# Transformer network with mixers, feed-forward, sparse attention and mixture of experts

A Trainium2 kernel in Tile, and a series of changes to it. Each change is traced through the code, then its result is given.

The kernel carries 512 tokens of width 1024 through mixer and feed-forward layers, then through layers of sparse attention and routed experts, using Python loops that are unrolled at build time plus one device loop in `overflow`. The streamed weights arrive by DMA through `Stream` and are split into a high and a low part, and `mm3` adds three matmul products of such parts in PSUM. A `Lane` gives each strand of work its own tags, so `L.P()`, `L.w()` and `L.s()` take PSUM and SBUF tiles from a fixed number of slots per tag. `merge` and `pipeline` interleave the strands in code order. Data dependencies between the instructions that touch a tile, and the release of its slot after the last access, order the engines.

## The inputs

The reference program's inputs, by name, type and shape:

~~~text
x: float32 [1, 512, 1024]
positions: int32 [1, 512]
ln_in_g: float32 [1024]
ln_in_b: float32 [1024]
w_in: float32 [2, 1024, 2496]
w_sc_conv: float32 [2, 3, 256]
w_gla_a_up: float32 [2, 2, 16, 128]
b_gla_a: float32 [2, 2, 128]
g_gla_head: float32 [2, 256]
g_mla_q: float32 [2, 256]
w_mla_uq: float32 [2, 256, 384]
g_mla_kv: float32 [2, 128]
w_mla_ukv: float32 [2, 128, 512]
w_cfm_dw: float32 [2, 31, 256]
g_cfm_ln: float32 [2, 256]
b_cfm_ln: float32 [2, 256]
g_branch: float32 [2, 1024]
w_out: float32 [2, 1024, 1024]
ln1_g: float32 [2, 1024]
ln1_b: float32 [2, 1024]
w_ffn_up: float32 [2, 1024, 5632]
w_ffn_dw: float32 [2, 3, 5632]
w_ffn_down: float32 [2, 2816, 1024]
ln2_g: float32 [2, 1024]
ln2_b: float32 [2, 1024]
mem_2: float32 [1, 256, 1024]
positions_2: int32 [1, 512]
w_in_2: float32 [2, 1024, 6216]
b_in_2: float32 [2, 6216]
pool_w_2: float32 [2, 4, 128, 128]
pool_scale_2: float32 [2, 512]
w_mem_kv_2: float32 [2, 1024, 1024]
w_br_2: float32 [2, 3, 512, 1024]
w_out_2: float32 [2, 1024, 1024]
ln1_g_2: float32 [2, 1024]
ln1_b_2: float32 [2, 1024]
w_router_2: float32 [1024, 16]
router_bias_2: float32 [16]
w1_2: float32 [2, 16, 1024, 512]
w3_2: float32 [2, 16, 1024, 512]
w2_2: float32 [2, 16, 512, 1024]
ln2_g_2: float32 [2, 1024]
ln2_b_2: float32 [2, 1024]
~~~

## The kernel

This version passes the check below. Parts that the changes do not touch are left out, as marked.

~~~python
import itertools
import math
from contextlib import ExitStack, contextmanager
import numpy as np
import concourse.bass as bass
import concourse.tile as tile
from concourse import mybir
from concourse.bass import ds
F32 = mybir.dt.float32
FR = mybir.dt.float32r
I32 = mybir.dt.int32
U8 = mybir.dt.uint8
AF = mybir.ActivationFunctionType
OP = mybir.AluOpType
AX = mybir.AxisListType
PSUM = bass.MemoryType.PSUM
DRAM = bass.MemoryType.DRAM
S = 512
D = 1024
NT = 4
EPS = 1e-5
ALPHA = math.sqrt(2.0)
FF = 2816
FT = 22
FFN_PARTS = (6, 4, 4, 4, 4)
NE = 16
NEG = -1.0e30
WIDE = 4
EXTRA = 8
# ... lines 30 to 36 left out
def tok_units(w, c, kp):
    blk = w[kp * 256:(kp + 1) * 256, c * 512:(c + 1) * 512]
    return blk.reshape(2, 128, 512).transpose(1, 0, 2).reshape(128, 1024)
def stack(units):
    return np.stack(units)
def cols(v):
    return v.reshape(-1, 128).T
def rng(a, n):
    return list(range(a, a + n))
def layout(i):
    A = {}
# ... lines 48 to 168 left out
def shape_constants():
# ... lines 170 to 183 left out
    r[64:96, 0] = np.tile(inv1, 2)
    r[96:, 0] = np.tile(inv1, 2)
# ... lines 186 to 188 left out
    r[:, 3] = np.tile(inv2, 4)
    r[:, 4] = math.pi / 2
    r[:, 5] = np.tile(np.repeat(np.float32([-1, 1]), 32), 2)
# ... lines 192 to 201 left out
    return c
def merge(*chains):
    live = [[g, float(total), 0.0] for g, total in chains]
    while live:
        for c in sorted(live, key=lambda c: c[2] / c[1]):
            try:
                cost = next(c[0])
            except StopIteration:
                live.remove(c)
                break
            if cost is not None:
                c[2] += cost
                break
def pipeline(n, *stages):
    k = len(stages)
    for step in range(n + k - 1):
        for s in reversed(range(k)):
            if 0 <= step - s < n:
                stages[s](step - s)
        yield 1.0
class Lane:
    def __init__(self, net, name, ps=0, w=0, v=0):
        self.net, self.name, self.np, self.nw, self.nv = net, name, ps, w, v
        self.pp, self.ps = net.pp, net.ps
    def tile(self, shape, dt, tag, bufs):
        net = self.net
        return self.pp.tile(list(shape), dt, tag=self.name + tag, bufs=bufs, name=net.nm(self.name + tag))
    def P(self, shape=(128, 512), bufs=None):
        net = self.net
        return self.ps.tile(list(shape), F32, tag=self.name + "P", bufs=bufs or self.np, name=net.nm(self.name + "P"))
    def w(self, shape=(128, 512), dt=F32):
        return self.tile(shape, dt, "w", self.nw)
    def v(self, shape=(128, 256), dt=F32):
        return self.tile(shape, dt, "v", self.nv)
    def s(self, shape, dt=F32):
        n = int(np.prod(shape[1:]))
        return self.tile(shape, dt, *(("s16", 12) if n <= 16 else ("s64", 4)))
    def d(self):
        return self.tile((128, 128), F32, "d", 2)
class Net:
    def __init__(self, tc, A, out, ctx, dump=None):
        self.tc, self.nc, self.A, self.out, self.ctx = tc, tc.nc, A, out, ctx
        self.dump = (lambda n, a: dump(self, n, a)) if dump else (lambda *a: None)
        P = lambda name, bufs, **k: ctx.enter_context(tc.tile_pool(name=name, bufs=bufs, **k))
# ... lines 246 to 254 left out
        self.ones = self.cst.tile([128, 128], F32, name="ones")
        nc.vector.memset(self.ones, 1.0)
        self.rc = self.const("rconst", 8)
        self.mhalf = self.cst.tile([128, 4], F32, name="mhalf")
        nc.vector.memset(self.mhalf, -0.5)
    @contextmanager
    def part(self, name):
        outer = getattr(self, "pp", None)
        with self.tc.tile_pool(name=name, bufs=1, reuse_waits="tile") as self.pp:
# ... lines 264 to 266 left out
    def phase(self, name):
        with self.part(name), self.tc.tile_pool(name=name + "_ps", bufs=1, space=PSUM, reuse_waits="tile") as self.ps:
            yield
    def const(self, name, w, pool=None):
        t = (pool or self.cst).tile([128, w], F32, name="c_" + name)
        self.nc.sync.dma_start(t, self.A[name])
        return t
    def nm(self, s):
        self.n += 1
        return f"{s}_{self.n}"
    def g8(self, dt=F32, shape=(128, 4, 512)):
        return self.g8p.tile(list(shape), dt, tag="g8", name=self.nm("g"))
    def new_h(self):
        a, b = self.g8(shape=(128, 2, D)), self.g8(shape=(128, 2, D))
        self.h = [a[:, 0], a[:, 1], b[:, 0], b[:, 1]]
    def row(self, L, name, n):
# ... lines 283 to 285 left out
        return t
    def mm3(self, ps, a, b, start, stop):
        mm = self.nc.tensor.matmul
        mm(ps, a[0], b[0], start=start, stop=False)
        mm(ps, a[0], b[1], start=False, stop=False)
        mm(ps, a[1], b[0], start=False, stop=stop)
    def split(self, hi, lo, src):
        self.nc.scalar.copy(hi, src)
        self.nc.vector.tensor_tensor(out=lo, in0=src, in1=hi.bitcast(F32), op=OP.subtract)
# ... lines 295 to 317 left out
    def stream(self, name):
        return Stream(self, self.A[name])
    def ln_rows(self, i):
        gb = self.g8(shape=(128, 2, D))
        src = self.A["ln_rows"]
        self.nc.sync.dma_start(gb, bass.AP(tensor=src.tensor, offset=src.offset + 2 * i * D,
                                           ap=[[0, 128], [1, 2 * D]]))
        return gb
    def new_x(self):
        return [self.g8(FR) for _ in range(2)], [self.g8(FR) for _ in range(2)]
    def ln_norm(self, L, t, gb, spill=None):
        nc = self.nc
        z = self.h[t]
        st = L.s([128, 2, 6])
        for c in range(2):
            nc.vector.bn_stats(st[:, c, :], z[:, c * 512:(c + 1) * 512])
        mv = L.s([128, 2])
        nc.vector.bn_aggr(mv, st)
        r = self.rsqrt(L, mv[:, 1:2], 1)
        nm = L.s([128, 1])
        nc.vector.scalar_tensor_tensor(nm, mv[:, 0:1], -1.0, r, op0=OP.mult, op1=OP.mult)
        for c in range(2):
            cs = slice(c * 512, c * 512 + 512)
            tmp = L.w()
            if c == 1:
                nc.scalar.activation(tmp, z[:, cs], AF.Identity, bias=nm, scale=r)
                nc.vector.tensor_tensor(out=tmp, in0=tmp, in1=gb[:, 0, cs], op=OP.mult)
                nc.gpsimd.tensor_tensor(out=z[:, cs], in0=tmp, in1=gb[:, 1, cs], op=OP.add)
            else:
                nc.vector.scalar_tensor_tensor(tmp, z[:, cs], mv[:, 0:1], gb[:, 0, cs], op0=OP.subtract, op1=OP.mult)
                nc.vector.scalar_tensor_tensor(z[:, cs], tmp, r, gb[:, 1, cs], op0=OP.mult, op1=OP.add)
        if spill is not None:
            nc.scalar.dma_start(out=spill[t * 128:(t + 1) * 128, :], in_=z)
    def to_feat(self, L, t, x):
        nc = self.nc
        z = self.h[t]
        c = slice(t * 128, (t + 1) * 128)
        for half in range(2):
            ps = L.P((128, 4, 128))
            for j in range(4):
                k = half * 4 + j
                nc.tensor.transpose(ps[:, j, :], z[:, k * 128:(k + 1) * 128], self.ident)
            self.split(x[0][half][:, :, c], x[1][half][:, :, c], ps)
# ... lines 361 to 364 left out
    def leave(self, t, x):
        h = list(self.h)
        def turn(L):
            keep, self.h = self.h, h
            self.to_feat(L, t, x)
            self.h = keep
        self.late.append(turn)
    def xk(self, x, k, c=slice(None)):
        return x[0][k // 4][:, k % 4, c], x[1][k // 4][:, k % 4, c]
    def fm(self, L, u, x):
# ... lines 375 to 388 left out
    def tokmaj(self, L, st, x, use):
        us = [st.next() for _ in range(4)]
        for t in range(NT):
# ... lines 392 to 397 left out
            yield 1
    def tokpart(self, L, st, lhs, kt, first):
        for c in range(2):
            ps = [L.P() for _ in range(NT)]
# ... lines 402 to 408 left out
            for t in range(NT):
                self.add_h(t, c, ps[t], first)
    def tokfinal(self, L, st, lhs, kt, first, done, turn=None):
        us = [[st.next() for _ in range(kt // 2)] for _ in range(2)]
        for t in range(NT):
            for c in range(2):
                ps = L.P()
                for k in range(kt):
                    u = us[c][k // 2]
                    self.mm3(ps, lhs(k, t), tuple(a[:, (k % 2) * 512:(k % 2 + 1) * 512] for a in u),
                             k == 0, k == kt - 1)
                self.add_h(t, c, ps, first)
            done(t)
            if turn is not None and t > 1:
                turn(t - 2)
# ... lines 424 to 436 left out
    def feat_rsqrt(self, L, sq, n):
        nc = self.nc
        r = self.feat_r(L, sq, n)
        R = L.P()
# ... lines 441 to 477 left out
    def start(self, plain=False):
        with self.phase("start"):
            L = Lane(self, "L", ps=4, w=6)
# ... lines 481 to 486 left out
            self.hd = self.dram.tile([S, D], F32, name=self.nm("hd"))
# ... lines 488 to 497 left out
    def reload(self):
        self.new_h()
        for t in range(NT):
            self.nc.sync.dma_start(self.h[t], self.hd[t * 128:(t + 1) * 128, :])
    def block1_consts(self):
        nc = self.nc
        with self.phase("c1"):
            L = Lane(self, "L", w=8)
            t = self.g8(F32, (128, 7, 128))
            nc.sync.dma_start(t, self.A["gmask"])
            self.gmask = self.blk.tile([128, 7, 128], U8, name="gmask")
            nc.vector.tensor_copy(self.gmask, t)
            self.trig = self.blk.tile([128, S], F32, name="trig1")
            self.angles(L, "pos", 0, 1, 2, self.trig)
    def mixers(self, l, x):
        with self.phase(f"mix{l}"):
            return self.mixers_(l, x)
    def mixers_(self, l, x):
        nc = self.nc
        ve, ac = nc.vector, nc.scalar
        A = Lane(self, "A", ps=2)
        G = Lane(self, "G", ps=2, w=5, v=11)
        M = Lane(self, "M", ps=2, w=7, v=5)
        C = Lane(self, "C", w=4)
        C.P = A.P
        LN = Lane(self, "N", w=2)
        LN.P = G.P
        V = self.pp.tile([128, 85], F32, tag="vec", bufs=1, name=self.nm("vec"))
# ... lines 526 to 531 left out
        wu = self.pp.tile([32, 256], F32, tag="wu", bufs=1, name=self.nm("wu"))
# ... lines 533 to 573 left out
        def pad():
            return self.pp.tile([128, S + 30], F32, tag="pad", bufs=3, name=self.nm("pad"))
# ... lines 576 to 615 left out
        def convolutions():
            yield from projections()
            y = branch(0)
            rs[0] = self.feat_r(C, [self.square(C, a) for a in ya], 256)
            for c in range(2):
                self.put(y[:, c], y[:, 2 + c], ya[c], g_br[:, c:c + 1])
            yield 1
            u = []
            for c in range(2):
                acc = self.pp.tile([128, S], F32, tag="cacc", bufs=2, name=self.nm("cacc"))
                ve.tensor_scalar(acc, ubs[c][:, 0:S], w_dw[:, 31 * c:31 * c + 1], None, op0=OP.mult)
                for j in range(1, 31):
                    ve.scalar_tensor_tensor(acc, ubs[c][:, j:j + S], w_dw[:, 31 * c + j:31 * c + j + 1], acc,
                                            op0=OP.mult, op1=OP.add)
                    if j % 10 == 0:
                        yield 0.5
                u.append(acc)
            P = C.P()
            for c in range(2):
                nc.tensor.matmul(P, self.ones, u[c], start=c == 0, stop=c == 1)
            sq = []
            for c in range(2):
                ve.scalar_tensor_tensor(u[c], P, -1.0 / 256, u[c], op0=OP.mult, op1=OP.add)
                sq.append(self.square(C, u[c]))
            yield 1
            R = self.feat_rsqrt(C, sq, 256)
            y = branch(3)
            for c in range(2):
                ve.scalar_tensor_tensor(u[c], u[c], g_cl[:, c:c + 1], R, op0=OP.mult, op1=OP.mult)
                ve.tensor_scalar(u[c], u[c], b_cl[:, c:c + 1], None, op0=OP.add)
                th = C.w()
                ac.activation(th, u[c], AF.Tanh, scale=0.5)
                ve.scalar_tensor_tensor(u[c], th, 1.0, u[c], op0=OP.add, op1=OP.mult)
                ve.tensor_scalar(u[c], u[c], 0.5, None, op0=OP.mult)
                self.put(y[:, c], y[:, 2 + c], u[c], g_br[:, 6 + c:7 + c])
            yield 1
            rs[3] = self.feat_r(C, [self.square(C, a) for a in u], 256)
            yield 1
            self.reload()
            for t in range(NT):
                ac.activation(self.h[t], self.h[t], AF.Copy, scale=ALPHA)
            us = [[ost.next() for _ in range(2)] for _ in range(2)]
            for t in range(NT):
                self.out_part(A, us, t, (0, 3), ys, lambda i: rs[i][:, t:t + 1])
                yield 5.2
            ready.add("out")
        def linear():
            ATd, far = yield from self.gla_scores(G, q, k, dec)
            while "values" not in ready:
                yield None
            ss = []
            for t in range(NT):
                yield from self.gla_out(G, t, ATd, far, gv, gm)
                q2, sq = G.v(), G.s([128, 1])
                ac.activation(q2, gm[t], AF.Square, accum_out=sq)
                rs[1, t] = self.rsqrt(G, sq, 1, scale=1.0 / 256)
            y = branch(1)
            for t in range(NT):
                ps = G.P((128, 2, 128))
                for c in range(2):
                    nc.tensor.transpose(ps[:, c], gm[t][:, c * 128:(c + 1) * 128], self.ident)
                ts = slice(t * 128, t * 128 + 128)
                for c in range(2):
                    self.put(y[:, c, ts], y[:, 2 + c, ts], ps[:, c], g_br[:, 2 + c:3 + c])
                yield 0.5
            ready.add("linear")
        def attended(t, O):
            y = ys[2] if t else branch(2)
            ts = slice(t * 128, t * 128 + 128)
            sq = M.v((128, 2, 128))
            ac.activation(sq, O, AF.Square)
            ps = M.P((128, 1))
            for c in range(2):
                nc.tensor.matmul(ps, sq[:, c], self.ones[:, 0:1], start=c == 0, stop=c == 1)
            rs[2, t] = self.rsqrt(M, ps, 1, scale=1.0 / 256)
            for c in range(2):
                self.put(y[:, c, ts], y[:, 2 + c, ts], O[:, c], g_br[:, 4 + c:5 + c])
            ready.add(("attention", t))
        def output():
            while "out" not in ready:
                yield None
            us = [[ost.next() for _ in range(2)] for _ in range(2)]
            gb.append(self.ln_rows(1 + 2 * l))
            for t in range(NT):
                while "linear" not in ready or ("attention", t) not in ready:
                    yield None
                self.out_part(A, us, t, (1, 2), ys, lambda i: rs[i, t])
                self.ln_norm(LN, t, gb[0])
                if t == 0:
                    nx.append(self.new_x())
                else:
                    self.to_feat(LN, t - 1, nx[0])
                yield 5.2
            self.leave(3, nx[0])
        ost = self.stream(f"wout{l}")
        merge((linear(), 52), (self.mla(M, wm, cq, ckv, kr, g_q, g_kv, attended), 48), (convolutions(), 105),
              (output(), 20))
        return nx[0]
    def out_part(self, L, us, t, pair, ys, r):
        for c in range(2):
            z = self.h[t][:, c * 512:(c + 1) * 512]
            for i, b in enumerate(pair):
                ps = L.P()
                for k in range(2):
                    lhs = tuple(ys[b][:, j + k, t * 128:(t + 1) * 128] for j in (0, 2))
                    self.mm3(ps, lhs, tuple(a[:, k * 512:(k + 1) * 512] for a in us[c][i]), k == 0, k == 1)
                self.nc.vector.scalar_tensor_tensor(z, ps, r(b), z, op0=OP.mult, op1=OP.add)
    def put(self, hi, lo, src, g):
        self.nc.scalar.activation(hi, src, AF.Copy, scale=g)
        self.nc.vector.scalar_tensor_tensor(lo, src, g, hi.bitcast(F32), op0=OP.mult, op1=OP.subtract)
    def gla_scores(self, L, q, k, dec):
        nc = self.nc
        ve, ac, po = nc.vector, nc.scalar, nc.gpsimd
        T = 1.0 / 16.0
        fs_bp = self.g8()
        FP, BS, FS, BP = dec[:, 0], dec[:, 1], fs_bp[:, 0], fs_bp[:, 1]
        FP2, BS2 = dec[:, 2], dec[:, 3]
        FS2, BP2 = fs_bp[:, 2], fs_bp[:, 3]
        ATd = self.g8()
        hw = lambda a, m: a.rearrange("p (n h m) -> p n h m", h=2, m=m)
        def diag(Q, K, lv):
            for h in range(4):
                ps = L.P((128, NT, 128))
                r = slice(32 * h, 32 * h + 32)
                for t in range(NT):
                    nc.tensor.matmul(ps[:, t, :], K[r, t * 128:(t + 1) * 128], Q[r, t * 128:(t + 1) * 128],
                                     start=True, stop=True, tile_position=(32 * h, 0))
                dst = ATd[:, h, :].rearrange("p (t x) -> p t x", t=NT)
                if lv is None:
                    ac.copy(dst, ps)
                else:
                    ve.copy_predicated(dst, self.gmask[:, lv:lv + 1, :].to_broadcast([128, NT, 128]), ps)
# ... lines 748 to 751 left out
        while m < S:
            if m < 128:
                Q, K = L.w(), L.w()
            else:
# ... lines 756 to 758 left out
                Q, K = qk[:, 2 * i], qk[:, 2 * i + 1]
# ... lines 760 to 768 left out
            else:
                K = k
# ... lines 771 to 800 left out
    def gla_out(self, L, t, ATd, far, gv, gm):
# ... lines 802 to 806 left out
        for h in range(4):
            r = slice(32 * h, 32 * h + 32)
            ps = L.P((128, 384))
            for i, s in enumerate(ss_t):
                _, Q, K = far[min(i, 1)]
# ... lines 812 to 841 left out
    def mla(self, L, wm, cq, ckv, kr, g_q, g_kv, attended):
        nc = self.nc
        ve, ac = nc.vector, nc.scalar
        R = self.feat_rsqrt(L, [self.square(L, a) for a in cq], 256)
# ... lines 846 to 848 left out
        R = self.feat_rsqrt(L, [self.square(L, ckv)], 128)
        ve.scalar_tensor_tensor(ckv, ckv, g_kv, R, op0=OP.mult, op1=OP.mult)
        yield 1
        Q, K = self.g8(), self.g8()
        T = self.trig
        v = []
        for t in range(NT):
            ps = L.P((128, 256))
            nc.tensor.matmul(ps, ckv[:, t * 128:(t + 1) * 128], wm[:, 1, 256:512], start=True, stop=True)
            vt = L.v()
            ac.copy(vt, ps)
            v.append(vt)
        yield 1
        def queries(h):
            ps = L.P()
            for k in range(2):
                o = (2 * h + k) * 128
                nc.tensor.matmul(ps, wm[:, 0, o:o + 128], cq[k], start=k == 0, stop=k == 1)
            ac.copy(Q[0:64, h], ps[0:64])
            tmp = L.w()
            ve.tensor_tensor(out=Q[64:96, h], in0=ps[64:96], in1=T[64:96], op=OP.mult)
            ve.tensor_tensor(out=tmp[64:96], in0=ps[96:128], in1=T[96:128], op=OP.mult)
            ve.tensor_tensor(out=Q[64:96, h], in0=Q[64:96, h], in1=tmp[64:96], op=OP.add)
        def keys(h):
            ps = L.P()
            nc.tensor.matmul(ps, wm[:, 1, h * 64:h * 64 + 128], ckv, start=True, stop=True)
            for j in range(2):
                ac.copy(K[0:64, h + j], ps[64 * j:64 * j + 64])
                nc.gpsimd.tensor_copy(K[64:96, h + j], kr[64:96])
        for h in (0, 2):
            keys(h)
# ... lines 880 to 883 left out
        PP, PT, O = {}, {}, {}
        def scores(i):
            t, h = divmod(i, 4)
            ps = L.P()
            nc.tensor.matmul(ps, Q[0:96, h, t * 128:(t + 1) * 128], K[0:96, h], start=True, stop=True)
            PP[i] = L.w()
            mx = L.s([128, 1])
            ve.reduce_max(out=mx, in_=ps, axis=AX.X)
            r = self.softmax(L, ps, mx, 96 ** -0.5, PP[i])
            ve.tensor_scalar(PP[i], PP[i], r, None, op0=OP.mult)
        def turn(i):
            pt = self.ps.tile([128, 4, 128], F32, tag="T", bufs=1, name=self.nm("T"))
            for j in range(4):
                nc.tensor.transpose(pt[:, j, :], PP[i][:, j * 128:(j + 1) * 128], self.ident)
            PT[i] = L.w((128, 4, 128))
            ac.copy(PT[i], pt)
        def attend(i):
            t, h = divmod(i, 4)
            if h == 0:
                O[t] = self.ps.tile([128, 2, 128], F32, tag="O", bufs=1, name=self.nm("O"))
            o = O[t][64 * (h % 2):64 * (h % 2) + 64, h // 2]
            for j in range(4):
                nc.tensor.matmul(o, v[j][:, h * 64:(h + 1) * 64], PT[i][:, j, :], start=j == 0, stop=j == 3,
                                 tile_position=(0, 64 * (h % 2)))
            if h == 3:
                attended(t, O[t])
        for _ in pipeline(16, scores, turn, attend):
            yield 2.2
    def ffn(self, l, x):
        with self.phase(f"ffn{l}"):
            return self.ffn_(l, x)
    def ffn_(self, l, x):
        nc = self.nc
        ve, ac = nc.vector, nc.scalar
        A = Lane(self, "A", ps=4, w=8)
        B = Lane(self, "B", ps=4, w=3)
        V = self.pp.tile([128, 132], F32, tag="vec", bufs=1, name=self.nm("vec"))
# ... lines 921 to 924 left out
        for part, n in enumerate(FFN_PARTS):
            hid = []
            for m in range(m0, m0 + n):
# ... lines 928 to 948 left out
                self.split(hid[-1][0], hid[-1][1], th)
            lhs = lambda k, t: tuple(a[:, t * 128:(t + 1) * 128] for a in hid[k])
            if part < len(FFN_PARTS) - 1:
                self.tokpart(B, dn, lhs, n, part == 0)
            else:
                gb = self.ln_rows(2 + 2 * l)
                nx = self.new_x()
                self.hd = self.dram.tile([S, D], F32, name=self.nm("hd"))
                self.tokfinal(B, dn, lhs, n, False, lambda t: self.ln_norm(B, t, gb, self.hd),
                              lambda t: self.to_feat(B, t, nx))
                for t in (2, 3):
                    self.leave(t, nx)
            m0 += n
        return nx
    def block2_consts(self):
        nc = self.nc
        with self.phase("c2"):
            L = Lane(self, "L", w=8)
# ... lines 967 to 969 left out
            self.tri, self.one_r = (self.blk.tile([128, 128], FR, name=n) for n in ("tri_r", "one_r"))
# ... lines 971 to 976 left out
            self.wr = [self.blk.tile([128, 8, 16], FR, name=f"wr{i}") for i in range(2)]
            self.split(self.wr[0], self.wr[1], wr.rearrange("p (k e) -> p k e", k=8))
            self.rb = self.blk.tile([128, 16], F32, name="rb")
            src = self.A["rbias"]
            nc.sync.dma_start(self.rb, bass.AP(tensor=src.tensor, offset=src.offset, ap=[[0, 128], [1, 16]]))
            self.rank = self.blk.tile([128, 2, 4], F32, name="rank")
            for j in range(2):
                nc.vector.tensor_scalar(self.rank[:, j], self.iota[:, 0:4], float(j - 3), None, op0=OP.add)
            self.ahead = [self.blk.tile([128, 16, 4 + i], F32, name=f"ahead{i}") for i in (1, 2, 3)]
            for a in self.ahead:
                nc.vector.memset(a, 0.0)
            self.dp1 = self.blk.tile([128, 8], F32, name="dp1")
            for j in range(8):
                nc.vector.tensor_scalar(self.dp1[:, j:j + 1], self.rc[:, 6:7], float(128 * j + 1), None, op0=OP.add)
            self.cos2 = self.blk.tile([128, S], F32, name="cos2")
            self.sin2 = self.blk.tile([128, S], F32, name="sin2")
            self.angles(L, "pos2", 3, 4, None, self.cos2)
            self.angles(L, "pos2", 3, None, 5, self.sin2)
            self.xd = self.dram.tile([S, D], F32, name="xd")
            self.yd = self.dram.tile([2 * S, D], F32, name="yd")
# ... lines 997 to 1009 left out
    def mixing_(self, l, x):
        nc = self.nc
        ve, ac = nc.vector, nc.scalar
        A = Lane(self, "A", ps=2)
        B = Lane(self, "B", ps=1, w=6)
        I = Lane(self, "I", ps=3, w=4)
        I.Ps = I.P
        V = self.pp.tile([128, 49], F32, tag="vec", bufs=1, name=self.nm("vec"))
        nc.sync.dma_start(V, self.A[f"xvec{l}"])
        bias = lambda i: V[:, i:i + 1]
        hb = self.pp.tile([128, 24], F32, tag="hb", bufs=1, name=self.nm("hb"))
        ve.tensor_scalar(hb, V[:, 21:45], 0.5, None, op0=OP.mult)
        kept = lambda tag, n=512: self.pp.tile([128, n], F32, tag=tag, bufs=1, name=self.nm(tag))
# ... lines 1023 to 1040 left out
        iw = self.pp.tile([128, NT, 8], F32, tag="iw", bufs=1, name=self.nm("iw"))
# ... lines 1042 to 1063 left out
        with self.part(f"xmem{l}"):
            H = Lane(self, "H", w=4, v=6)
            H.P = I.P
            merge((self.index(I, iq, ik2, iw, mb), 8), (projections(), 12),
                  (self.memory(H, kv, queries, bm), 18))
        acc = [self.g8(), self.g8()]
        bst, gst = self.stream(f"wbr{l}"), self.stream(f"xgate{l}")
        bd = [self.pp.tile([128, NT, S], FR, tag="bd%d" % i, bufs=1, name=self.nm("bd")) for i in range(2)]
        qk = {}
        def heads():
            for j in range(4):
                q, k = (self.pp.tile([128, S], F32, tag=n, bufs=2, name=self.nm(n)) for n in "qk")
# ... lines 1076 to 1080 left out
        def gates(n, br, out=None):
            for m in range(8):
# ... lines 1083 to 1089 left out
                for k in range(4):
                    self.mm3(ps, tuple(a[:, o + k * 128:o + (k + 1) * 128] for a in u),
                             (br[0][:, k], br[1][:, k]), k == 0, k == 3)
                a = acc[m // 4][:, m % 4]
                if n == 0:
                    ve.scalar_tensor_tensor(a, th, 1.0, ps, op0=OP.add, op1=OP.mult)
                else:
# ... lines 1097 to 1099 left out
                    else:
                        ve.tensor_tensor(out=th, in0=a, in1=th, op=OP.add)
                        hi, lo = self.xk(out, m)
                        ac.activation(hi, th, AF.Copy, scale=0.5)
                        ve.scalar_tensor_tensor(lo, th, 0.5, hi.bitcast(F32), op0=OP.mult, op1=OP.subtract)
                yield 1
        def early():
            yield from gates(0, bm)
            yield from gates(1, bp)
        with self.part(f"xatt{l}"):
            merge((heads(), 7), (self.attention(I, qk, v, mb, bd), 34), (early(), 16))
        m = self.new_x()
        merge((gates(2, bd, m), 1))
        return m
    def merged(self, l, m, logits):
        nc = self.nc
        A = Lane(self, "A", ps=3)
        N = Lane(self, "N", ps=3, w=4)
        R = Lane(self, "R", ps=2)
        self.reload()
        ost = self.stream(f"xwout{l}")
        gb = self.ln_rows(5 + 2 * l)
        lhs = lambda k0: (lambda k, t: self.xk(m, k0 + k, slice(t * 128, t * 128 + 128)))
        self.tokfinal(A, ost, lhs(0), 4, True, lambda t: None)
        x = self.new_x()
        low = R.P((NE, S))
        lg = R.P((128, NT, NE))
        def router(t):
            c = slice(t * 128, t * 128 + 128)
            for k in range(8):
                self.mm3(low[:, c], (self.wr[0][:, k], self.wr[1][:, k]), self.xk(x, k, c), k == 0, k == 7)
            sb = N.tile((NE, 128), F32, "low", 2)
            nc.scalar.copy(sb, low[:, c])
            nc.tensor.transpose(lg[:, t], sb, self.ident[0:NE, 0:NE])
        self.tokfinal(A, ost, lhs(4), 4, False, lambda t: self.ln_norm(N, t, gb, self.xd),
                      lambda t: self.to_feat(N, t, x))
        self.to_feat(N, 2, x)
        for t in range(3):
            router(t)
        self.to_feat(N, 3, x)
        router(3)
        nc.scalar.activation(logits, lg, AF.Tanh, scale=0.5)
    def index(self, L, iq, ik2, iw, mb):
        nc = self.nc
        ve, ac = nc.vector, nc.scalar
        ve.memset(mb[0], 0.0)
        ve.memset(mb[0][0:64, 64:128], NEG)
        for t in range(1, NT):
            n = 128 * (t + 1)
            sc = mb[t]
            for h in range(8):
                r = slice(64 * (h % 2), 64 * (h % 2) + 64)
                ps = L.P((128, n))
                nc.tensor.matmul(ps, iq[r, h // 2, t * 128:(t + 1) * 128], ik2[r, :n], start=True, stop=True)
                rel = L.w()
                ac.activation(rel[:, :n], ps, AF.Relu, scale=0.125)
                if h == 0:
                    ve.tensor_scalar(sc, rel[:, :n], iw[:, t, 0:1], None, op0=OP.mult)
                else:
                    ve.scalar_tensor_tensor(sc, rel[:, :n], iw[:, t, h:h + 1], sc, op0=OP.mult, op1=OP.add)
                if h % 4 == 3:
                    yield 1
            ve.memset(sc[0:64, n - 64:n], -2e38)
            for i in range(16):
                m8 = L.s([128, 8])
                ve.max(m8, sc)
                ve.match_replace(sc, m8, sc, -3e38)
                if i % 8 == 7:
                    yield 1
            ve.tensor_scalar(sc, sc, -3e38, NEG, op0=OP.not_equal, op1=OP.mult)
    def memory_kv(self, L, l, mem):
# ... lines 1171 to 1175 left out
        for h in range(4):
            u = ms.next()
            ps = L.P((128, 256))
            for k in range(8):
                self.mm3(ps, tuple(a[:, k * 128:(k + 1) * 128] for a in u),
                         (mem[0][:, k], mem[1][:, k]), k == 0, k == 7)
            ac.copy(mk[:, h], ps)
        vp = [L.P() for _ in range(2)]
        for kp in range(4):
            u = ms.next()
            for j in range(2):
                k = 2 * kp + j
                for t in range(2):
                    c = slice(t * 128, t * 128 + 128)
                    self.mm3(vp[t], (mem[0][:, k, c], mem[1][:, k, c]),
                             tuple(a[:, j * 512:(j + 1) * 512] for a in u), k == 0, k == 7)
        for t in range(2):
            ac.copy(kv[:, 2 + t], vp[t])
        return kv
    def memory(self, L, kv, queries, br):
# ... lines 1196 to 1198 left out
        PP, PT, O = {}, {}, {}
        def scores(i):
            h, t = divmod(i, NT)
            ps = L.P((128, 256))
            nc.tensor.matmul(ps, queries[h][:, t * 128:(t + 1) * 128], mk[:, h], start=True, stop=True)
            PP[i] = L.v()
            mx = L.s([128, 1])
            ve.reduce_max(out=mx, in_=ps, axis=AX.X)
            r = self.softmax(L, ps, mx, 128 ** -0.5, PP[i])
            ac.activation(PP[i], PP[i], AF.Copy, scale=r)
        def turn(i):
            pt = self.ps.tile([128, 2, 128], F32, tag="T", bufs=1, name=self.nm("T"))
            for j in range(2):
                nc.tensor.transpose(pt[:, j, :], PP[i][:, j * 128:(j + 1) * 128], self.ident)
            PT[i] = L.v((128, 2, 128))
            ac.copy(PT[i], pt)
        def attend(i):
            h, t = divmod(i, NT)
            if t == 0:
                O[h] = self.ps.tile([128, S], F32, tag="O", bufs=1, name=self.nm("O"))
            for j in range(2):
                nc.tensor.matmul(O[h][:, t * 128:(t + 1) * 128], kv[:, 2 + j, h * 128:(h + 1) * 128], PT[i][:, j, :],
                                 start=j == 0, stop=j == 1)
            if t == NT - 1:
                self.split(br[0][:, h], br[1][:, h], O[h])
        while 0 not in queries:
            yield None
        for i, _ in enumerate(pipeline(16, scores, turn, attend)):
            yield 1
            while i + 1 < 16 and (i + 1) // NT not in queries:
                yield None
    def pool(self, L, g, ps, bias, V, pw, br):
# ... lines 1231 to 1247 left out
        ps = L.P()
        nc.tensor.matmul(ps, pw[:, g * 128:(g + 1) * 128], d, start=True, stop=True)
        sc = V[:, 45 + g:46 + g]
        ac.activation(br[0][:, g], ps, AF.Copy, scale=sc)
        ve.scalar_tensor_tensor(br[1][:, g], ps, sc, br[0][:, g].bitcast(F32), op0=OP.mult, op1=OP.subtract)
    def attention(self, L, qk, v, mb, br):
        nc = self.nc
        ve, ac = nc.vector, nc.scalar
        PP, PT, O = {}, {}, {}
        def scores(i):
            j, hh, t = i // 8, i // 4 % 2, i % 4
            q, k = qk[j]
            r = slice(64 * hh, 64 * hh + 64)
            n = 128 * (t + 1)
            ps = L.P((128, n))
            nc.tensor.matmul(ps, q[r, t * 128:n], k[r, :n], start=True, stop=True)
            sm = L.w()[:, :n]
            mx = L.s([128, 1])
            ve.tensor_tensor_reduce(sm, ps, mb[t], op0=OP.add, op1=OP.max, scale=1.0, scalar=-3e38, accum_out=mx)
            rr = self.softmax(L, sm, mx, 0.125, sm)
            ve.tensor_scalar(sm, sm, rr, None, op0=OP.mult)
            PP[i] = sm
        def turn(i):
            t = i % 4
            pt = self.ps.tile([128, t + 1, 128], F32, tag="T", bufs=1, name=self.nm("T"))
            for s in range(t + 1):
                nc.tensor.transpose(pt[:, s, :], PP[i][:, s * 128:(s + 1) * 128], self.ident)
            PT[i] = self.pp.tile([128, 4, 128], F32, tag="PT", bufs=2, name=self.nm("PT"))
            ac.copy(PT[i][:, :t + 1], pt)
        def attend(i):
            j, hh, t = i // 8, i // 4 % 2, i % 4
            h = 2 * j + hh
            if i % 8 == 0:
                O[j] = self.ps.tile([128, S], F32, tag="O", bufs=1, name=self.nm("O"))
            for s in range(t + 1):
                nc.tensor.matmul(O[j][64 * hh:64 * hh + 64, t * 128:(t + 1) * 128], v[:, s, h * 64:(h + 1) * 64],
                                 PT[i][:, s, :], start=s == 0, stop=s == t, tile_position=(0, 64 * hh))
            if i % 8 == 7:
                self.split(br[0][:, j], br[1][:, j], O[j])
        while 0 not in qk:
            yield None
        for i, _ in enumerate(pipeline(32, scores, turn, attend)):
            yield 1
            while i + 1 < 32 and (i + 1) // 8 not in qk:
                yield None
    def route(self, L, l, th):
        nc = self.nc
        ve = nc.vector
        tt = lambda o, a, b, op: ve.tensor_tensor(out=o, in0=a, in1=b, op=op)
        stt = ve.scalar_tensor_tensor
        kt = lambda shape: self.pp.tile([128] + shape, F32, tag="keep%d" % len(shape), bufs=5, name=self.nm("keep"))
        rt = lambda shape: L.tile([128] + shape, F32, "rt", 9)
# ... lines 1300 to 1305 left out
        m1, m2, m3 = (L.s([128, 16]) for _ in range(3))
        flat = lambda a: a.rearrange("p x a -> p (x a)")
        tt(flat(hi), pair[:, :, 0], pair[:, :, 1], OP.max)
        tt(flat(lo), pair[:, :, 0], pair[:, :, 1], OP.min)
        D = self.ahead
# ... lines 1311 to 1330 left out
        stt(e2, e1, 100.0, i4.to_broadcast([128, NT, 4]), op0=OP.mult, op1=OP.add)
        rank = lambda k: self.rank[:, k:k + 1, :].to_broadcast([128, 16, 4])
        top = [rt([NT * 4, 4]) for _ in range(3)]
        tt(top[0], diff[0], rank(1), OP.is_le)
# ... lines 1335 to 1341 left out
        both = L.tile([128, 5, 16], FR, "both", 1)
        ve.tensor_scalar(both[:, 4], self.iota[:, 0:16], 0.0, None, op0=OP.mult)
        grp = lambda a: a.rearrange("p t (g e) -> p (t g) e", e=4)
        tt(grp(both[:, 0:4]), top[0], ogb, OP.mult)
        E = [kt([NT, 16]) for _ in range(2)]
        for j in range(2):
            tt(grp(E[j]), top[1 + j], ogb, OP.mult)
        rk = L.P((128, 5, 16))
        mm = nc.tensor.matmul
        mm(rk, self.tri, both, start=True, stop=False)
        for t in range(NT):
            mm(rk[:, t + 1:5], self.one_r, both[:, t:t + 1].to_broadcast([128, 4 - t, 16]), start=False, stop=t == NT - 1)
        t = [rt([NT, 16]) for _ in range(2)]
        sc = [L.s([128, NT]) for _ in range(2)]
# ... lines 1356 to 1361 left out
        X = [L.tile([128, NT, 32], F32, "X", 2) for _ in range(2)]
        wide = lambda a: a.unsqueeze(2).to_broadcast([128, NT, 16])
        for j in range(2):
            tt(X[j][:, :, 0:16], E[j], wide(self.dp1[:, 4 * j:4 * j + 4]), OP.mult)
        r = [kt([NT]) for _ in range(2)]
        t = [rt([NT, 16]) for _ in range(2)]
        for j in range(2):
            tt(t[j], E[j], rk[:, 0:4], OP.mult)
        cnt = L.s([128, 16])
        ve.tensor_copy(cnt, rk[:, 4, :])
        ve.reciprocal(wsum, wsum)
        for j in range(2):
# ... lines 1374 to 1379 left out
        T = L.P((128, 32))
        for j in range(2):
            for t in range(NT):
                oh = L.d()
                ve.tensor_scalar(oh, self.iota, r[j][:, t:t + 1], None, op0=OP.is_equal)
                mm(T, oh, X[j][:, t], start=(j, t) == (0, 0), stop=(j, t) == (1, NT - 1))
        idx = self.slots(L, T, 16)
        t16 = lambda name: self.pp.tile([128, 16], F32, name=f"{name}{l}")
        nx, xs, xe, one = t16("nx"), t16("xs"), t16("xe"), t16("one")
        ve.tensor_scalar(nx, cnt, 128.5, None, op0=OP.is_gt)
        for c in (256.5, 384.5):
            stt(nx, cnt, c, nx, op0=OP.is_gt, op1=OP.add)
        ve.memset(one, 1.0)
        ve.tensor_tensor_scan(xe, one, nx, 0.0, op0=OP.mult, op1=OP.add)
        tt(xs, xe, nx, OP.subtract)
        ctr = self.pp.tile([128, 1], F32, name=f"ctr{l}")
        ve.memset(ctr, 0.0)
        n = self.pp.tile([128, 1], I32, name=f"nblk{l}")
        ve.tensor_copy(n, xe[:, 15:16])
        return idx, (E, g, r, xs, xe, ctr, n)
    def slots(self, L, T, n):
        ve = self.nc.vector
        out = self.pp.tile([128, 3, n], I32, name=self.nm("slots"), tag="slot%d" % n, bufs=1)
        none, second, d = (L.s([128, n]) for _ in range(3))
        ve.tensor_scalar(none, T[:, 0:n], 0.0, 65536.0, op0=OP.is_equal, op1=OP.mult)
        ve.tensor_scalar(second, T[:, 0:n], 512.5, -512.0, op0=OP.is_gt, op1=OP.mult)
        ve.scalar_tensor_tensor(d, T[:, 0:n], -1.0, none, op0=OP.add, op1=OP.add)
        ve.tensor_tensor(out=out[:, 1], in0=d, in1=second, op=OP.add)
        ve.tensor_copy(out[:, 0], d)
        ve.tensor_copy(out[:, 2].bitcast(F32), T[:, n:2 * n])
        return out
    def gather(self, xg, idx, e):
        self.nc.gpsimd.indirect_dma_start(out=xg, out_offset=None, in_=self.xd,
                                          in_offset=bass.IndirectOffsetOnAxis(ap=idx[:, 1, e:e + 1], axis=0),
                                          bounds_check=S - 1, oob_is_err=False)
    def turn(self, L, xg):
        xt = L.tile((128, 2, 8, 128), FR, "xt", 1)
        for half in range(2):
            ps = L.P((128, 4, 128))
            for j in range(4):
                k = half * 4 + j
                self.nc.tensor.transpose(ps[:, j, :], xg[:, k * 128:(k + 1) * 128], self.ident)
            self.split(xt[:, 0, half * 4:half * 4 + 4], xt[:, 1, half * 4:half * 4 + 4], ps)
        return xt
    def up(self, L, st, xt):
# ... lines 1425 to 1427 left out
        for i in range(2):
            for kp in range(4):
                u = st.next()
                for j in range(2):
                    k = 2 * kp + j
                    self.mm3(ph[i], (xt[:, 0, k], xt[:, 1, k]), tuple(a[:, j * 512:(j + 1) * 512] for a in u),
                             k == 0, k == 7)
        a = L.tile((128, 512), F32, "a", 2)
# ... lines 1436 to 1439 left out
    def down(self, L, st, a, idx, e):
# ... lines 1441 to 1445 left out
        hi, lo = L.tile((128, 4, 128), FR, "hi", 1), L.tile((128, 4, 128), FR, "lo", 1)
        ac.activation(hi, ps, AF.Copy, scale=0.5)
        ve.scalar_tensor_tensor(lo, ps, 0.5, hi.bitcast(F32), op0=OP.mult, op1=OP.subtract)
        y = L.tile((128, D), F32, "y", 1)
# ... lines 1450 to 1460 left out
    def moe(self, l, lg, last):
        nc = self.nc
        ve, ac = nc.vector, nc.scalar
        L = Lane(self, "L", ps=1)
        T, H, Y = Lane(self, "T", ps=2), Lane(self, "H", ps=2, w=3), Lane(self, "Y", ps=3)
        idx, info = self.route(L, l, lg)
        turns = itertools.count()
        def wide():
            if next(turns) in range(WIDE, WIDE + EXTRA):
                return self.g8(shape=(128, 2, D)), nc.sync
            return self.wide.tile([128, 2, D], F32, tag="wide", bufs=WIDE, name=self.nm("wide")), nc.sync
# ... lines 1472 to 1489 left out
        self.hd = self.dram.tile([S, D], F32, name=self.nm("hd"))
        x = None if last else self.new_x()
        for t in range(NT):
            yy = self.wide.tile([128, 2, D], F32, tag="wide", bufs=WIDE, name=self.nm("yy"))
# ... lines 1494 to 1502 left out
    def overflow(self, L, lanes, l, xg, info):
# ... lines 1504 to 1507 left out
        with self.tc.For_i(0, rv, 1):
# ... lines 1509 to 1520 left out
            T = L.P((128, 2))
            for j in range(2):
                m = L.tile([128, NT, 16], F32, "rt", 9)
# ... lines 1524 to 1527 left out
                for t in range(NT):
                    X = L.s([128, 2])
# ... lines 1530 to 1557 left out
    def run2(self, x, upto):
        with self.part("block2"):
            self.blk = self.pp
            self.block2_consts()
            for l in range(2):
                m = self.mixing(l, x)
                with self.part(f"wide{l}"):
                    self.wide = self.pp
                    lg = self.pp.tile([128, NT, NE], F32, tag="lg", bufs=1, name=self.nm("lg"))
                    with self.phase(f"xout{l}"):
                        self.merged(l, m, lg)
                    if upto == 101 + 10 * l:
                        return self.finish()
                    with self.phase(f"moe{l}"):
                        x = self.moe(l, lg, l == 1)
                    if upto == 102 + 10 * l:
                        return self.finish()
# ... lines 1575 to 1578 left out
class Stream:
    def __init__(self, net, src, base=None, wide=None):
        self.net, self.src, self.base, self.wide, self.i = net, src, base, wide, 0
    def load(self, n):
        net, i = self.net, self.i
        queue = net.nc.sync
        if n == 1:
            raw = net.rawp.tile([128, 1, 1024], F32, tag="raw", name=net.nm("raw"))
# ... lines 1587 to 1591 left out
    def next(self):
# ... lines 1593 to 1598 left out
        hi = net.ringp.tile([128, 1024], FR, tag="hi", name=net.nm("hi"))
        lo = net.ringp.tile([128, 1024], FR, tag="lo", name=net.nm("lo"))
        net.split(hi, lo, raw)
        return hi, lo
def body(tc, A, out, upto=99, dump=None):
    with ExitStack() as ctx:
        Net(tc, A, out, ctx, dump).run(upto)
def kernel(**inputs):
    import concourse.bacc as bacc
    from concourse.bass_utils import run_bass_kernel_spmd
    nc = bacc.Bacc("TRN2", target_bir_lowering=False, num_devices=1)
    arrays = layout(inputs)
    A = {n: nc.dram_tensor("in_" + n, a.shape, mybir.dt.from_np(a.dtype), kind="ExternalInput").ap()
         for n, a in arrays.items()}
    out = nc.dram_tensor("out_0", (S, D), F32, kind="ExternalOutput").ap()
    with tile.TileContext(nc) as tc:
        body(tc, A, out)
    r = run_bass_kernel_spmd(nc, [{"in_" + n: a for n, a in arrays.items()}], core_ids=[0])
    return r.results[0]["out_0"].reshape(1, S, D)
~~~

## The check

Each version is built for the chip and then run in the instruction-level simulator with its race detector on. The run must end, and the outputs must be finite and agree with the reference within bounds. A version can fail by a data race (a PSUM bank conflict among them), a semaphore race, a deadlock, NaN or inf, wrong values, a read of memory that it has not written, or a refusal by the build. The simulator fills memory that was never written with NaN and refuses most reads of bytes that still belong to an earlier tile. Tile gives a tile its slot at its first write; tiles of one tag take their slots in the order in which the code first writes them, while other ready work may be reordered; a deadlock over slots is found when the kernel is built.

## Change 1, to the kernel above

~~~diff
--- before.py
+++ after.py
@@ -1113,31 +1113,24 @@
         return m
     def merged(self, l, m, logits):
         nc = self.nc
-        A = Lane(self, "A", ps=3)
-        N = Lane(self, "N", ps=3, w=4)
-        R = Lane(self, "R", ps=2)
+        A = Lane(self, "A", ps=2)
+        N = Lane(self, "N", ps=2, w=4)
+        R = Lane(self, "R", ps=1)
         self.reload()
         ost = self.stream(f"xwout{l}")
         gb = self.ln_rows(5 + 2 * l)
         lhs = lambda k0: (lambda k, t: self.xk(m, k0 + k, slice(t * 128, t * 128 + 128)))
         self.tokfinal(A, ost, lhs(0), 4, True, lambda t: None)
         x = self.new_x()
-        low = R.P((NE, S))
         lg = R.P((128, NT, NE))
-        def router(t):
-            c = slice(t * 128, t * 128 + 128)
+        def turn(t):
+            self.to_feat(N, t, x)
             for k in range(8):
-                self.mm3(low[:, c], (self.wr[0][:, k], self.wr[1][:, k]), self.xk(x, k, c), k == 0, k == 7)
-            sb = N.tile((NE, 128), F32, "low", 2)
-            nc.scalar.copy(sb, low[:, c])
-            nc.tensor.transpose(lg[:, t], sb, self.ident[0:NE, 0:NE])
-        self.tokfinal(A, ost, lhs(4), 4, False, lambda t: self.ln_norm(N, t, gb, self.xd),
-                      lambda t: self.to_feat(N, t, x))
-        self.to_feat(N, 2, x)
-        for t in range(3):
-            router(t)
-        self.to_feat(N, 3, x)
-        router(3)
+                self.mm3(lg[:, t, :], self.xk(x, k, slice(t * 128, t * 128 + 128)),
+                         (self.wr[0][:, k], self.wr[1][:, k]), k == 0, k == 7)
+        self.tokfinal(A, ost, lhs(4), 4, False, lambda t: self.ln_norm(N, t, gb, self.xd), turn)
+        for t in (2, 3):
+            turn(t)
         nc.scalar.activation(logits, lg, AF.Tanh, scale=0.5)
     def index(self, L, iq, ik2, iw, mb):
         nc = self.nc
~~~

The change computes the router logits directly in `lg` with tokens on partitions, dropping `low`, `sb` and the transposes, moves the work into `turn`, and gives the lanes `A`, `N` and `R` 2, 2 and 1 PSUM slots. Two things are to be checked: whether each accumulation group in `lg` is complete before the next group's `start`, and whether `mm3`'s swapped operands give the layout `logits` expects.

`lg` is [128, 4, 16] fp32, 256 bytes per partition in one bank. Each call of `turn` issues `to_feat` and then 8 × 3 matmuls into `lg[:, t, :]`, with `start` on the first and `stop` on the last. The calls come for t = 0 and 1 inside `tokfinal` and for 2 and 3 after it. Accesses to one bank of a tile keep code order, and the transposes and `A` matmuls between groups go to banks of their own. The Trainium skill's page "PSUM — Partial Sum Buffer" states that such a start clears written bits over the bank and leaves the data. All 24 products of group t are in by then, and no later matmul adds to its columns.

`mm3` passes `a` as the stationary operand. `self.xk(...)` is [128 features, 128 tokens] and `self.wr[0][:, k]` is [128, 16], so the product is [128 tokens, 16], which is one `t` of `logits`. The products high·high, high·low and low·high form the same set after the swap. With `low` gone, `lg` alone uses the slot of `RP`, and the lanes take five of eight banks.

Verdict: it passes the check.

Result: the version passed the check.

## Change 2, on top of change 1

~~~diff
--- before.py
+++ after.py
@@ -1377,6 +1377,8 @@
                 ve.tensor_scalar(oh, self.iota, r[j][:, t:t + 1], None, op0=OP.is_equal)
                 mm(T, oh, X[j][:, t], start=(j, t) == (0, 0), stop=(j, t) == (1, NT - 1))
         idx = self.slots(L, T, 16)
+        cnt = L.s([128, 16])
+        ve.tensor_copy(cnt, rk[:, 4, :])
         t16 = lambda name: self.pp.tile([128, 16], F32, name=f"{name}{l}")
         nx, xs, xe, one = t16("nx"), t16("xs"), t16("xe"), t16("one")
         ve.tensor_scalar(nx, cnt, 128.5, None, op0=OP.is_gt)
~~~

The change adds, after the call of `slots` in `route`, a second `cnt` tile and a second copy of `rk[:, 4, :]` into it. Two things are to be checked: whether every read of `rk` can finish before `T` is first written in the one slot of tag `LP`, and whether the new `cnt` can take its turn in tag `Ls16`, after `none`, `second` and `d`, without waiting on `T`.

`moe` builds `L = Lane(self, "L", ps=1)`, so `rk` and `T` share the single slot of tag `LP`. `rk` is read by two `tt(t[j], E[j], rk[:, 0:4], OP.mult)`, by the first copy into `cnt` and now by a copy placed after `slots`. `T` is first written by `mm(T, oh, X[j][:, t], ...)` at (j, t) = (0, 0), and that write needs `rk` released. The release therefore requires the new copy to run first. Its source is `rk` alone, so its data would allow that.

Its destination is a [128, 16] tile, so `L.s` puts it in tag `Ls16` with 12 slots. `none`, `second` and `d` in `slots` have the same tag and come earlier in the code, and tiles of one tag are first written in code order, however many slots are free. The write of `none` reads `T[:, 0:n]`.

The circle closes: `T` waits for `rk`'s slot, `rk` waits for the new copy, the copy waits its turn behind `none`, and `none` waits for `T`. None of the four can move.

Verdict: it deadlocks.

Result: the version deadlocked.

~~~text
DeadlockException: Deadlock detected!
Tile raw_3787_18439 (needed by I-18440, InstDMACopy from kernel.py::1585) is waiting for a slot of tag 'raw' of pool 'raw' (bufs=3); all of that tag's slots are held by raw_3775_18343, raw_3779_18375, raw_3783_18407.
Tile hi_2999_15224 (needed by I-15226, InstTensorCopy from kernel.py::293) is waiting for a slot of tag 'hi' of pool 'ring' (bufs=4); all of that tag's slots are held by hi_2989_15180, hi_2991_15190, hi_2994_15202, hi_2996_15212.
Tile LP_2968_15102 (needed by I-15105, InstMatmult from kernel.py::1378) is waiting for a slot of tag 'LP' of pool 'moe0_ps' (bufs=1); all of that tag's slots are held by LP_2953_15065.
[cut]
~~~

## Change 3, to the kernel above

~~~diff
--- before.py
+++ after.py
@@ -901,10 +901,13 @@
             t, h = divmod(i, 4)
             if h == 0:
                 O[t] = self.ps.tile([128, 2, 128], F32, tag="O", bufs=1, name=self.nm("O"))
-            o = O[t][64 * (h % 2):64 * (h % 2) + 64, h // 2]
+            if h % 2 == 0:
+                return
             for j in range(4):
-                nc.tensor.matmul(o, v[j][:, h * 64:(h + 1) * 64], PT[i][:, j, :], start=j == 0, stop=j == 3,
-                                 tile_position=(0, 64 * (h % 2)))
+                for b in range(2):
+                    c = (h - 1 + b) * 64
+                    nc.tensor.matmul(O[t][64 * b:64 * b + 64, h // 2], v[j][:, c:c + 64], PT[i - 1 + b][:, j, :],
+                                     start=j == 0, stop=j == 3, tile_position=(0, 64 * b))
             if h == 3:
                 attended(t, O[t])
         for _ in pipeline(16, scores, turn, attend):
~~~

The change makes `attend` in `mla` skip even heads and, at each odd head, issue the matmuls of both heads of the pair alternately into the two partition halves of `O[t]`. Two things are to be checked: whether a `start` in one half of `O[t]` leaves the other half's open accumulation intact, and whether `PT[i - 1]` keeps its slot of tag `Mw` until the odd head has read it.

`O[t]` is [128, 2, 128] fp32, 1 KiB per partition in one bank. For `b` = 0 the output is partitions 0 to 63, for `b` = 1 partitions 64 to 127, each 64 wide because `v[j][:, c:c + 64]` has 64 columns. The Trainium skill's page "PSUM — Partial Sum Buffer" states that a start clears bits only on the 32-partition quadrants it writes. The start at `b` = 0 touches quadrants 0 and 1, the one at `b` = 1 quadrants 2 and 3, so each four-step sum goes on undisturbed. At h = 3 the sums of block 0 are already closed, and clearing bits leaves their data.

At step s `pipeline` issues `attend(s - 2)`, `turn(s - 1)`, then `scores(s)`. Tag `Mw` thus runs `PT[i - 1]`, `PP[i]`, `PT[i]`, `PP[i + 1]`, and then comes `attend(i)`. That is four of seven slots, and none of these tiles needs a later one to be produced. `PT[i - 1]` is released only after the odd head's matmuls. `c` and `PT[i - 1 + b]` name the same head in each half, so the sums match the heads.

Verdict: it passes the check.

Result: the version passed the check.

## Change 4, to the kernel above

~~~diff
--- before.py
+++ after.py
@@ -1384,6 +1384,8 @@
                 ve.tensor_scalar(oh, self.iota, r[j][:, t:t + 1], None, op0=OP.is_equal)
                 mm(T, oh, X[j][:, t], start=(j, t) == (0, 0), stop=(j, t) == (1, NT - 1))
         idx = self.slots(L, T, 16)
+        cnt = L.s([128, 16])
+        ve.tensor_copy(cnt, rk[:, 4, :])
         t16 = lambda name: self.pp.tile([128, 16], F32, name=f"{name}{l}")
         nx, xs, xe, one = t16("nx"), t16("xs"), t16("xe"), t16("one")
         ve.tensor_scalar(nx, cnt, 128.5, None, op0=OP.is_gt)
~~~

The change allocates `cnt` again in `route` once `slots` has returned, and fills it with another copy of `rk[:, 4, :]`. Two things are to be checked: whether the first write of this `cnt`, ordered in tag `Ls16` behind the tiles of `slots`, can happen before `T` is written, and whether `rk` is free of pending reads when `T` takes the single slot of tag `LP`.

The lane in `moe` is `Lane(self, "L", ps=1)`, and `route` takes both `rk` and `T` from `L.P`, which gives them one slot of tag `LP` between them. `rk` has that slot first. Its added reader, `ve.tensor_copy(cnt, rk[:, 4, :])`, stands after the eight matmuls that fill `T` and after `slots`. The slot passes to `T` only when every reader of `rk` has finished, so this copy has to precede the first `mm(T, oh, ...)`.

`L.s([128, 16])` counts 16 elements and so uses tag `Ls16`. In code order that tag receives `none`, `second` and `d` from `slots`, and then the new `cnt`. First writes within a tag follow that order, so twelve slots give no way past it. `none` is written by `ve.tensor_scalar(none, T[:, 0:n], ...)`, which needs the finished `T`.

Scheduling therefore stops at the first matmul into `T`. It needs the slot of `rk`; `rk` still has the copy pending; the copy stands behind `none`; `none` reads `T`. Two `oh` tiles can be made meanwhile, and the third waits in tag `Ld` for a matmul that cannot start.

Verdict: it deadlocks.

Result: the version deadlocked.

~~~text
DeadlockException: Deadlock detected!
Tile raw_3792_18452 (needed by I-18453, InstDMACopy from kernel.py::1592) is waiting for a slot of tag 'raw' of pool 'raw' (bufs=3); all of that tag's slots are held by raw_3780_18356, raw_3784_18388, raw_3788_18420.
Tile hi_3004_15237 (needed by I-15239, InstTensorCopy from kernel.py::293) is waiting for a slot of tag 'hi' of pool 'ring' (bufs=4); all of that tag's slots are held by hi_2994_15193, hi_2996_15203, hi_2999_15215, hi_3001_15225.
Tile wide_3090_15597 (needed by I-15598, InstDMACopy from kernel.py::1592) is waiting for a slot of tag 'wide' of pool 'wide0' (bufs=4); all of that tag's slots are held by wide_3003_15235, wide_3008_15257, wide_3071_15520, wide_3076_15542.
[cut]
~~~

## Change 5, to the kernel above

~~~diff
--- before.py
+++ after.py
@@ -1255,7 +1255,7 @@
         ve, ac = nc.vector, nc.scalar
         PP, PT, O = {}, {}, {}
         def scores(i):
-            j, hh, t = i // 8, i // 4 % 2, i % 4
+            j, t, hh = i // 8, i // 2 % 4, i % 2
             q, k = qk[j]
             r = slice(64 * hh, 64 * hh + 64)
             n = 128 * (t + 1)
@@ -1268,20 +1268,23 @@
             ve.tensor_scalar(sm, sm, rr, None, op0=OP.mult)
             PP[i] = sm
         def turn(i):
-            t = i % 4
+            t = i // 2 % 4
             pt = self.ps.tile([128, t + 1, 128], F32, tag="T", bufs=1, name=self.nm("T"))
             for s in range(t + 1):
                 nc.tensor.transpose(pt[:, s, :], PP[i][:, s * 128:(s + 1) * 128], self.ident)
-            PT[i] = self.pp.tile([128, 4, 128], F32, tag="PT", bufs=2, name=self.nm("PT"))
+            PT[i] = self.pp.tile([128, 4, 128], F32, tag="PT", bufs=3, name=self.nm("PT"))
             ac.copy(PT[i][:, :t + 1], pt)
         def attend(i):
-            j, hh, t = i // 8, i // 4 % 2, i % 4
-            h = 2 * j + hh
+            j, t, hh = i // 8, i // 2 % 4, i % 2
             if i % 8 == 0:
                 O[j] = self.ps.tile([128, S], F32, tag="O", bufs=1, name=self.nm("O"))
+            if hh == 0:
+                return
             for s in range(t + 1):
-                nc.tensor.matmul(O[j][64 * hh:64 * hh + 64, t * 128:(t + 1) * 128], v[:, s, h * 64:(h + 1) * 64],
-                                 PT[i][:, s, :], start=s == 0, stop=s == t, tile_position=(0, 64 * hh))
+                for b in range(2):
+                    c = (2 * j + b) * 64
+                    nc.tensor.matmul(O[j][64 * b:64 * b + 64, t * 128:(t + 1) * 128], v[:, s, c:c + 64],
+                                     PT[i - 1 + b][:, s, :], start=s == 0, stop=s == t, tile_position=(0, 64 * b))
             if i % 8 == 7:
                 self.split(br[0][:, j], br[1][:, j], O[j])
         while 0 not in qk:
@@ -1611,7 +1614,7 @@
     A = {n: nc.dram_tensor("in_" + n, a.shape, mybir.dt.from_np(a.dtype), kind="ExternalInput").ap()
          for n, a in arrays.items()}
     out = nc.dram_tensor("out_0", (S, D), F32, kind="ExternalOutput").ap()
-    with tile.TileContext(nc) as tc:
+    with tile.TileContext(nc, schedule_with_timeline_sim=True) as tc:
         body(tc, A, out)
     r = run_bass_kernel_spmd(nc, [{"in_" + n: a for n, a in arrays.items()}], core_ids=[0])
     return r.results[0]["out_0"].reshape(1, S, D)
~~~

The change reorders `attention` so that a pair's two heads alternate, issues both heads' matmuls together into `O[j]`, gives `PT` three buffers, and sets `schedule_with_timeline_sim=True`. Two things are to be checked: whether `PT[i - 1]` and `PT[i]` both hold their slots until `attend(i)` has read them, and whether the interleaved accumulation groups in the two halves of `O[j]` leave each other's `has_written` bits alone.

At step s `pipeline` issues `attend(s - 2)`, `turn(s - 1)` and `scores(s)`. For odd i the tag `PT` receives `PT[i - 1]` at step i and `PT[i]` at step i + 1, and `attend(i)` opens step i + 2 ahead of `PT[i + 1]`. Two of three slots are held, and each is released only after the matmuls that read it, whatever order the scheduling flag picks for ready work. With `t = i // 2 % 4` both tiles of a pair have the same `t`; `turn` fills blocks 0 to t and `range(t + 1)` reads just those. `i - 1` has `hh` 0 and `i` has `hh` 1, matching `b` and `c`.

`O[j]` is 512 fp32 columns, one whole bank. The outputs are 64 partitions each, quadrants 0 and 1 for `b` = 0 and quadrants 2 and 3 for `b` = 1. The Trainium skill's page "PSUM — Partial Sum Buffer" states that groups in different quadrants of one bank are independent, so neither start clears the other half's bits. Each `t` closes both groups before the next opens, and `i % 8 == 7` is still the last pair before `split`.

Verdict: it passes the check.

Result: the version passed the check.

## Change 6, to the kernel above

~~~diff
--- before.py
+++ after.py
@@ -1113,9 +1113,9 @@
         return m
     def merged(self, l, m, logits):
         nc = self.nc
-        A = Lane(self, "A", ps=3)
-        N = Lane(self, "N", ps=3, w=4)
-        R = Lane(self, "R", ps=2)
+        A = Lane(self, "A", ps=2)
+        N = Lane(self, "N", ps=2, w=4)
+        R = Lane(self, "R", ps=1)
         self.reload()
         ost = self.stream(f"xwout{l}")
         gb = self.ln_rows(5 + 2 * l)
~~~

The change lowers the PSUM slots of the lanes `A`, `N` and `R` in `merged` from 3, 3 and 2 to 2, 2 and 1. Two things are to be checked: whether all accesses to `low` can finish before `lg` is first written in the one slot of tag `RP`, and whether the four copies into `sb` can proceed through the two slots of tag `Nlow` without waiting on `lg`.

With `ps=1`, `R.P` has one slot of tag `RP`, and `merged` takes two tiles from it. `low` is written first, by the matmuls of `router(0)`, and is used in all four calls; its last reader is `nc.scalar.copy(sb, low[:, c])` in `router(3)`. `lg` is first written by `nc.tensor.transpose(lg[:, t], sb, ...)` in `router(0)`. That transpose, and the three after it, must wait until all four copies have left `low`.

The copies go into `sb`, from `N.tile((NE, 128), F32, "low", 2)`, so tag `Nlow` has two slots. The copies for t = 0 and t = 1 fill both. An `sb` is released only after its transpose has read it, and that transpose writes `lg`.

The copy for t = 2 therefore waits for an `sb` slot, that slot waits for the transpose of t = 0, the transpose waits for the slot of `RP`, and `low` keeps that slot until the copies for t = 2 and t = 3 are done. The matmuls into `low` for t = 0, 1 and 2 can run, those for t = 3 stand behind the copy for t = 2 in the same bank, and the circle stays shut.

Verdict: it deadlocks.

Result: the version deadlocked.

~~~text
DeadlockException: Deadlock detected!
Tile raw_3791_18450 (needed by I-18451, InstDMACopy from kernel.py::1590) is waiting for a slot of tag 'raw' of pool 'raw' (bufs=3); all of that tag's slots are held by raw_3779_18354, raw_3783_18386, raw_3787_18418.
Tile hi_3003_15235 (needed by I-15237, InstTensorCopy from kernel.py::293) is waiting for a slot of tag 'hi' of pool 'ring' (bufs=4); all of that tag's slots are held by hi_2993_15191, hi_2995_15201, hi_2998_15213, hi_3000_15223.
Tile RP_2875_14641 (needed by I-14922, InstMatmult from kernel.py::1133) is waiting for a slot of tag 'RP' of pool 'xout0_ps' (bufs=1); all of that tag's slots are held by RP_2874_14640.
[cut]
~~~
